# A change to a kernel

A Trainium2 kernel in raw Bass. Each change is traced through the code before it is run; then its result is given, and at the end why.

## The inputs

From the reference program:

~~~python
D_MODEL = 1024
BATCH = 1
SEQ = 256
DEPTH = 2
N_MIXERS = 2
MIX_WIDTH = 2 * D_MODEL
EPS = 1e-6
MEM_LEN = 256
MEM_HEADS = 4
MEM_WIDTH = MIX_WIDTH // 4
MEM_HEAD_DIM = MEM_WIDTH // MEM_HEADS
SSD_HEAD_DIM = 64
SSD_INNER = MIX_WIDTH - MEM_WIDTH
SSD_HEADS = SSD_INNER // SSD_HEAD_DIM
SSD_GROUPS = 4
SSD_HEADS_PER_GROUP = SSD_HEADS // SSD_GROUPS
SSD_STATE = 128
SSD_CONV = 4
SSD_CHUNK = 128
SSD_CONV_DIM = SSD_INNER + 2 * SSD_GROUPS * SSD_STATE
SSD_IN = SSD_INNER + SSD_CONV_DIM + SSD_HEADS + MEM_WIDTH
SB_HEAD_DIM = 128
SB_WIDTH = MIX_WIDTH - MEM_WIDTH
SB_HEADS = SB_WIDTH // SB_HEAD_DIM
SB_BLOCK = 128
SB_IN = 3 * SB_WIDTH + MEM_WIDTH
FFN_HIDDEN = ((-(-8 * D_MODEL // 3) + 255) // 256) * 256
N_SSD_LAYERS = (DEPTH + 1) // 2
N_SB_LAYERS = DEPTH // 2
kernel_name = "hybrid_ssd_stickbreak_memxattn_trunk"
~~~

The reference program's inputs, by name, type and shape:

~~~text
x: float32 [1, 256, 1024]
mem: float32 [1, 256, 1024]
mix_norm_g: float32 [2, 1024]
ffn_norm_g: float32 [2, 1024]
mem_norm_g: float32 [1024]
mem_w_kv: float32 [2, 1024, 1024]
mem_q_norm_g: float32 [2, 128]
mem_k_norm_g: float32 [2, 128]
ssd_w_in: float32 [1, 1024, 4632]
ssd_conv_w: float32 [1, 4, 2560]
ssd_conv_b: float32 [1, 2560]
ssd_dt_bias: float32 [1, 24]
ssd_a_log: float32 [1, 24]
ssd_d: float32 [1, 24]
ssd_norm_g: float32 [1, 1536]
ssd_w_out: float32 [1, 2048, 1024]
sb_w_in: float32 [1, 1024, 5120]
sb_q_norm_g: float32 [1, 128]
sb_k_norm_g: float32 [1, 128]
sb_w_out: float32 [1, 2048, 1024]
ffn_w_gate_up: float32 [2, 1024, 5632]
ffn_w_down: float32 [2, 2816, 1024]
~~~

## The kernel

This version passes the check below. Parts that the changes do not touch are left out, as marked.

~~~python
from contextlib import ExitStack
import concourse.bass as bass
from concourse import mybir
P = 128
SEQ, D, MEM = 256, 1024, 256
TOK = SEQ // P
KT = D // P
MIX = 2 * D
MEM_W = MIX // 4
MEM_HEADS = 4
INNER = MIX - MEM_W
GROUPS, STATE, HP = 4, 128, 64
HEADS = INNER // HP
HPG = HEADS // GROUPS
GW = INNER // GROUPS
CONV = 4
CONV_DIM = INNER + 2 * GROUPS * STATE
SB_HEADS = INNER // P
FFN = ((-(-8 * D // 3) + 255) // 256) * 256
EPS = 1e-6
FT = CONV_DIM // P
MT = MIX // P
HT = FFN // P
SCALE = float(P) ** -0.5
RING = 4
COLS = 512
UNIT_KT = 4
QM0 = INNER + CONV_DIM
DTQ = (HEADS + MEM_W) // 2
XB = INNER
# ... lines 31 to 37 left out
FFN_BLOCKS = FFN // 256
OUT0_ROWS = [12, 0, 14, 2, 4, 6, 8, 10]
OUT1_ROWS = [12, 14, 0, 2, 4, 6, 8, 10]
DOWN_ROWS = list(range(0, HT, 2))
# ... lines 42 to 49 left out
UNITS = U_DOWN1 + len(DOWN_ROWS)
U_SEG = 17
# ... lines 52 to 59 left out
GC = [(g, c) for g in range(GROUPS) for c in range(TOK)]
HEAD_NORMS = ["qm0", "km0", "km1", "qm1", "k0", "k1", "k2", "q0", "q1", "q2"]
PLAN = {u: [] for u in range(-1, UNITS)}
def _plan():
    def at(u, *steps):
        PLAN[u] += steps
    def block_end(name):
        names = [n for n, _, _ in IN0]
        if name in names:
            return U_IN0 + 2 * names.index(name) + 1
        return U_IN1 + 2 * [n for n, _, _ in IN1].index(name) + 1
    def input_transposes(u, p):
        at(u, *[("xT", p, t, h) for t in range(TOK) for h in range(2)])
    at(-1, ("par", 0))
    input_transposes(-1, 0)
    at(1, ("par", 1))
    at(4, ("dt",))
    at(6, ("cs",))
    at(7, ("hT", "qm0", 0), ("hT", "qm0", 1), ("memnorm",))
    at(8, ("csT",))
    for i, u in enumerate((2, 8, 10, 12, 14)):
        for h in range(2):
            at(u + h, ("xb", i, h))
            if i >= 3:
                continue
            at((u if i else 6) + h + 1, ("silu", i, h))
        if i == 0:
            at(7, ("memT", 0, 0), ("memT", 0, 1))
        elif i == 1:
            at(9, ("memT", 1, 0), ("memT", 1, 1))
        elif i == 2:
            at(11, ("Bn",))
        elif i == 3:
            at(12, ("G", 0), ("G", 1))
        if i >= 3:
            at(u + 1, ("xsn", i - 3, 0), ("xsn", i - 3, 1), ("silu", i, 0))
            if i == 3:
                at(u + 2, ("silu", i, 1))
    at(16, ("silu", 4, 1))
    at(17, ("xsn", 2, 0), ("xsn", 2, 1))
    at(17, ("hT", "km0", 0), ("hT", "km0", 1))
    for i in range(len(GC) + 2):
        if 1 <= i <= len(GC):
            at(U_SEG + i, ("seg", *GC[i - 1]), ("segm", *GC[i - 1]))
        if i >= 2:
            g, c = GC[i - 2]
            at(U_SEG + i, ("yd", g, c))
            at(U_SEG + i, ("yo", g) if c else ("st", g))
    def memory_attention(l, u_scores, u_p, u_o):
        for u, (hp, t) in zip(u_scores, [(0, 0), (0, 1), (1, 0), (1, 1)]):
            at(u, ("sc", l, hp, t))
            at(u + 1, ("pn", l, hp, t))
        for hp in range(2):
            at(u_p[2 * hp], ("pT", l, 2 * hp))
            at(u_p[2 * hp + 1], ("pT", l, 2 * hp + 1))
            at(u_o[hp], ("mo", l, hp))
        for steps in PLAN.values():
            if ("mo", l, 0) in steps and ("pT", l, 2) in steps:
                assert steps.index(("mo", l, 0)) < steps.index(("pT", l, 2))
# ... lines 119 to 123 left out
    at(31, *[("yT", j) for j in range(3, 6)])
    input_transposes(U_FFN0 - 1, 1)
    for l, u in ((0, U_FFN0), (1, U_FFN1)):
        for j in range(FFN_BLOCKS):
            at(u + 2 * j + 2, ("ffnT", l, j))
    input_transposes(U_IN1 - 1, 2)
    u = block_end("v0") + 1
    pairs = SB_HEADS // 2
    for i in range(pairs + 1):
        if i < pairs:
            at(u + 2 * i, ("z", 2 * i), ("z", 2 * i + 1))
            at(u + 2 * i + 1, ("zd", 2 * i), ("zd", 2 * i + 1))
        if i > 0:
            b = 2 * i - 1
            at(u + 2 * i, ("sps", b), ("C", b - 1), ("C", b))
            at(u + 2 * i + 1, ("O", b - 1), ("O", b))
    for n in ("qm1", "k0", "k1", "k2", "q0", "q1", "q2"):
        at(block_end(n) + 2, ("hT", n, 0), ("hT", n, 1))
    k = block_end("qm1") + 4
    memory_attention(1, (k, k + 2, k + 2, k + 4), (k + 5, k + 5, k + 8, k + 8), (k + 6, k + 12))
    for n in HEAD_NORMS:
        at(block_end("dtq1" if n == "qm0" else n) + 1, ("hn", n))
    input_transposes(U_FFN1 - 1, 3)
_plan()
NO_BANK = ("gate", "silu", "seg", "segm", "pn", "dt", "memnorm", "sps", "zd", "hn")
EARLY, MIDDLE = ("seg", "pn", "zd", "sps", "hn"), ("segm",)
USES = {s: i for i, s in enumerate(s for u in sorted(PLAN) for s in PLAN[u] if s[0] not in NO_BANK)}
NAT = {"B": ("xb", 0, 1), "qm0": ("hT", "qm0", 1), "C": ("xb", 1, 1), "xs0": ("xb", 2, 1),
       "xs1": ("xb", 3, 1), "xs2": ("xb", 4, 1), "km0": ("hT", "km0", 1), "km1": ("hT", "km1", 1)}
NAT.update({n: ("hT", n, 1) for n in ("qm1", "k0", "k1", "k2", "q0", "q1", "q2")})
NAT_ORDER = list(NAT)
assert HEAD_NORMS == [n for n in NAT_ORDER if n[0] in "kq"]
CONV_TILES = [12, 16, 0, 4, 8]
def trunk(nc, x, mem, mix_norm_g, ffn_norm_g, mem_norm_g, mem_w_kv, mem_q_norm_g, mem_k_norm_g,
          ssd_w_in, ssd_conv_w, ssd_conv_b, ssd_dt_bias, ssd_a_log, ssd_d, ssd_norm_g, ssd_w_out,
          sb_w_in, sb_q_norm_g, sb_k_norm_g, sb_w_out, ffn_w_gate_up, ffn_w_down, out):
    F, R, I32 = mybir.dt.float32, mybir.dt.float32r, mybir.dt.int32
    ACT, ALU, AX = mybir.ActivationFunctionType, mybir.AluOpType, mybir.AxisListType
    ctx = ExitStack()
    with ctx:
        def sb(name, shape, dt=F):
            return ctx.enter_context(nc.sbuf_tensor(name, shape, dt))
        def under(specs):
            guards = [nc.sbuf_tensor(*s) for s in specs]
            made = [g.__enter__() for g in guards]
            for g in reversed(guards):
                g.__exit__(None, None, None)
            return made
        UW = UNIT_KT * COLS
# ... lines 173 to 176 left out
        aT_lo = sb("aT_lo", [P, KT, SEQ], R)
        xr = sb("xr", [P, TOK, D])
        nat = [sb(f"nat{i}", [P, TOK, COLS]) for i in range(2)]
        sq = sb("sq", [P, D])
        hg2 = sb("hg", [P, 2, 4, P])
        hg = [hg2[:, i] for i in range(2)]
# ... lines 183 to 188 left out
        ROWS_A, ROWS_B = 80 + 20 + 8, 16 + 12 + 6
# ... lines 190 to 195 left out
        def cols(n):
            taken[0] += n
            return small[:, taken[0] - n:taken[0]]
# ... lines 199 to 214 left out
        bcT, xsT, bn, gm, xpad, xdte, seg = under(
            [("bcT", [P, 8, SEQ], F), ("xsT", [P, 4, SEQ], F), ("bn", [P, 4, P], F),
             ("gm", [P, GROUPS, 2, P], F), ("xpad", [P, 2, HPG, P], F), ("xdte", [P, GW], F),
             ("seg", [P, 2, HPG, P], F)])
# ... lines 219 to 225 left out
        mT_lo = sb("mT_lo", [P, KT, SEQ], R)
# ... lines 227 to 236 left out
        def qmT(l, h):
            return qmT0[:, h:h + 2, :] if l == 0 else hg[h // 2].rearrange("p (a b) t -> p a (b t)", a=2)
        acc = [[ctx.enter_context(nc.psum_tensor(f"acc{i}{j}", [P, COLS], F)) for j in range(2)]
               for i in range(2)]
        bank = [ctx.enter_context(nc.psum_tensor(f"bank{i}", [P, COLS], F)) for i in range(4)]
        cs_rows = nc.dram_tensor("cs_rows", (TOK * GROUPS, HPG * P), F, kind="Internal").ap()
        sems = {}
        def S(name):
            if name not in sems:
                sems[name] = ctx.enter_context(nc.semaphore(name))
            return sems[name]
        raw_landed = [S(f"raw_landed{i}") for i in range(RING)]
        hi_ready, lo_ready, unit_used = S("hi_ready"), S("lo_ready"), S("unit_used")
        acc_done = S("acc_done")
        acc_free = [S(f"acc_free{i}") for i in range(2)]
        bank_full = [S(f"bank_full{i}") for i in range(4)]
        bank_read = [S(f"bank_read{i}") for i in range(4)]
        def col_unit(w, c0, width, half):
            rows = w[half * UNIT_KT * P:(half + 1) * UNIT_KT * P, c0:c0 + width]
            return rows.rearrange("(t p) n -> p t n", p=P)
        def gate_up_unit(l, j, half):
            return [col_unit(ffn_w_gate_up[l], g * FFN + j * 256, 256, half) for g in range(2)]
        def row_unit(w, kt):
            return w[kt * P:(kt + 2) * P, :].rearrange("(t p) n -> p t n", p=P)
        SRC = []
        for name, c0, width in IN0:
# ... lines 263 to 271 left out
        LANDED = []
        for u, (src, _) in enumerate(SRC):
            LANDED.append((LANDED[u - RING] if u >= RING else 0) + 16 * (2 if isinstance(src, list) else 1))
        PIECES = [2 if u < 2 else 1 for u in range(UNITS)]
        def split_count(u, piece):
            return sum(PIECES[:u]) + piece + 1
        def piece_cols(u, piece):
            n = SRC[u][1] // PIECES[u]
            return slice(piece * n, (piece + 1) * n)
        def wait_landed(eng, u, piece):
            if piece == 0:
                eng.wait_ge(raw_landed[u % RING], LANDED[u])
            else:
                eng.wait_ge(S(f"raw_rest{u}"), 16)
        ENDS = {}
        for i, (name, _, width) in enumerate(IN0):
            ENDS[U_IN0 + 2 * i + 1] = ("block", A_IN0 + i, name, width)
        for i, (name, _, width) in enumerate(IN1):
# ... lines 290 to 300 left out
        def wait_acc(eng, u, j, rows_j=None):
            kind, a = ENDS[u][:2]
            if j == (3 if kind == "rows" else 1):
                eng.wait_ge(unit_used, u + 1)
            else:
                eng.wait_ge(acc_done, done_before[a] + j + 1)
        ROWS_AT = [A_OUT0, A_DOWN0, A_OUT1, A_DOWN1]
        MODE = {}
# ... lines 309 to 317 left out
        def wait_acc_read(eng, a, j):
            eng.wait_ge(acc_free[a % 2], col_free[a] - TOK + j + 1)
        def T(step):
            return bank[USES[step] % 4]
        def wait_full(eng, step):
            eng.wait_ge(bank_full[USES[step] % 4], USES[step] // 4 + 1)
        def wait_read(eng, step):
            eng.wait_ge(bank_read[USES[step] % 4], USES[step] // 4 + 1)
        def filled(step, ins):
            ins.then_inc(bank_full[USES[step] % 4], 1)
        def read(step, ins):
            ins.then_inc(bank_read[USES[step] % 4], 1)
        BLOCK_ACC = {n: A_IN0 + i for i, (n, _, _) in enumerate(IN0)}
        BLOCK_ACC.update({n: A_IN1 + i for i, (n, _, _) in enumerate(IN1)})
        def natb(name):
            return nat[NAT_ORDER.index(name) % 2]
        def each(ap, n):
            return ap.unsqueeze(2).broadcast_to([P, ap.shape[1], n])
        def whole(ap, k):
            return ap.unsqueeze(1).broadcast_to([P, k, ap.shape[1]])
        def heads_of(c, g, n=HPG, first=0):
            at = c * HEADS + g * HPG + first
            return slice(at, at + n)
        def conv_w(j, ft):
            return vcol[:, j * FT + ft:j * FT + ft + 1]
        def conv_b(ft):
            return vcol[:, 80 + ft:81 + ft]
        MIX_G = ROWS_A + ROWS_B
        XT_GAIN = [MIX_G, ROWS_A, MIX_G + KT, ROWS_A + KT, 100]
        NORM_G = ROWS_A + 16
        MQ, MK, SQ_, SK_ = ROWS_A + 28, ROWS_A + 30, ROWS_A + 32, ROWS_A + 33
        def xt_index(step):
            if step[0] == "memT":
                return 4 + 2 * step[1] + step[2]
            _, p, t, h = step
            return (0 if p == 0 else 4 + 4 * p) + 2 * t + h
        def weights(h):
            c = slice(0, SEQ) if h % 2 == 0 else slice(SEQ, SEQ + P)
            return lsb[:, h // 2 % 2 * 2:h // 2 % 2 * 2 + 2, c]
        SC_ORDER = [(l, hp, t) for l in range(2) for hp in range(2) for t in range(TOK)]
        block = ctx.enter_context(nc.Block())
        @block.sync
        def _(sp):
            def x_in(t):
                for h in range(2):
                    c = slice(h * COLS, (h + 1) * COLS)
                    sp.dma_start(xr[:, t, c], x[0, t * P:(t + 1) * P, c]).then_inc(S(f"x_landed{t}{h}"), 16)
            def cs_out():
                wait_read(sp, ("csT",))
                sp.dma_start(cs_rows.rearrange("k (h t) -> (k h) t", h=HPG),
                             vrow[0:TOK * HEADS, 2, :]).then_inc(S("cs_rows_written"), 16)
            def decays_in(i):
                g, c = GC[i]
                sp.wait_ge(S("cs_rows_written"), 16)
                if i >= 3:
                    wait_full(sp, ("yd", *GC[i - 3]))
                k = c * GROUPS + g
                sp.dma_start(segs[i % 3].rearrange("p h t -> p (h t)"),
                             cs_rows[k:k + 1, :].broadcast_to([P, HPG * P])).then_inc(S(f"decays_landed{i % 3}"), 16)
            def piece_in(u, piece):
                src, n = SRC[u]
                dst = raw[u][:, 0:n].rearrange("p (t n) -> p t n", t=UNIT_KT)
                kk = slice(piece * 2, piece * 2 + 2)
                sem = S(f"raw_rest{u}") if piece else raw_landed[u]
                sp.dma_start(dst[:, kk, :], src[:, kk, :]).then_inc(sem, 16)
            x_in(0)
            piece_in(0, 0)
            x_in(1)
            piece_in(0, 1)
            piece_in(1, 0)
            piece_in(1, 1)
            for u in range(2, UNITS):
                if u == RING + 3:
                    for t in range(TOK):
                        sp.dma_start(memn[:, t, :], mem[0, t * P:(t + 1) * P, :]).then_inc(S("mem_landed"), 16)
                src, n = SRC[u]
                if u >= RING:
                    sp.wait_ge(unit_used, u - RING + 1)
                srcs = src if isinstance(src, list) else [src]
                dst = raw[u % RING][:, 0:n].rearrange("p (t g n) -> p t g n", t=srcs[0].shape[1], g=len(srcs))
                for g, part in enumerate(srcs):
                    sp.dma_start(dst[:, :, g, :], part).then_inc(raw_landed[u % RING], 16)
                if u == 8 + RING:
                    cs_out()
                if U_SEG - 1 <= u - RING < U_SEG - 1 + len(GC):
                    decays_in(u - RING - U_SEG + 1)
# ... lines 404 to 451 left out
            def diag_mask(v):
                return nc.gpsimd.tensor_tensor(v, v, whole(tlt[:], 2), ALU.mult)
# ... lines 454 to 472 left out
        def _(act):
            made = [0]
            def link(ins):
                made[0] += 1
                ins.then_inc(S("act_seq"), 1)
                act.wait_ge(S("act_seq"), made[0])
            def f(out_, in_, func=ACT.Copy, **k):
                return nc.scalar.activation(out_, in_, func, **k)
            act.dma_start(vrow[0:16, 2, :], mix_norm_g.rearrange("l (f p) -> (l f) p", p=P)).then_inc(S("gain_landed"), 16)
            act.preload_act_table_set("natural_log_exp_and_others")
            split_at = [0]
            def split_piece(v, piece):
                c = piece_cols(v, piece)
                wait_landed(act, v, piece)
                f(hi[v % RING][:, c], raw[v % RING][:, c]).then_inc(hi_ready, 1)
            def split_to(u):
                while split_at[0] < min(u, UNITS):
                    for piece in range(PIECES[split_at[0]]):
                        split_piece(split_at[0], piece)
                    split_at[0] += 1
            def first_inputs():
                split_piece(0, 0)
                for h in range(2):
                    step_xT(("xT", 0, 0, h))
                split_piece(0, 1)
                for h in range(2):
                    step_xT(("xT", 0, 1, h))
                split_at[0] = 1
                split_to(3)
            ssq_sums = [0]
            def sum_squares(p, src):
                i = ssq_sums[0]
                for t in range(TOK):
                    f(sq[:], src[:, t, :], ACT.Square, accum_out=ssq_x[:, t:t + 1]).then_inc(S("x_ssq"), 1)
                    act.wait_ge(S("x_ssq"), TOK * i + t + 1)
                ssq_sums[0] += 1
            def end_block(u, a, name, width):
                rs = rstd_x[4 if name[1:2] == "m" and name[0] in "kv" else (0 if u < U_OUT0 else 2)]
                if name == "B":
                    act.wait_ge(S("rstd"), 1)
                if name == "km0":
                    act.wait_ge(S("rstd"), 2)
                if name == "qm1":
                    act.wait_ge(S("rstd"), 4)
                if name in NAT_ORDER and NAT_ORDER.index(name) >= 2:
                    wait_full(act, NAT[NAT_ORDER[NAT_ORDER.index(name) - 2]])
                for t in range(TOK):
                    wait_acc(act, u, t)
                    ps, r = acc[a % 2][t], rs[:, t:t + 1]
                    if name == "dtq0":
                        link(f(dtv[:, t * HEADS:(t + 1) * HEADS], ps[:, 0:HEADS], scale=r))
                        last = f(natb("qm0")[:, t, 0:width - HEADS], ps[:, HEADS:width], scale=r)
                    elif name == "dtq1":
                        last = f(natb("qm0")[:, t, DTQ - HEADS:MEM_W], ps[:, 0:width], scale=r)
# ... lines 527 to 538 left out
                if name in HEAD_NORMS:
# ... lines 540 to 542 left out
                    if i:
                        act.wait_ge(S("nat_normed"), i)
                    f(sq[:], natb(name)[:].rearrange("p t n -> p (t n)"), ACT.Square).then_inc(S("squares"), 1)
            def dt_scan():
                act.wait_ge(S("dt_biased"), 1)
                link(f(dta, dtv, ACT.Abs))
                link(f(dta, dta, ACT.Exp, scale=-1.0))
                f(dta, dta, ACT.Ln, bias=1.0).then_inc(S("dt_log"), 1)
                act.wait_ge(S("head_vectors_landed"), 48)
                f(alog_b, alog_b, ACT.Exp).then_inc(S("dt_log"), 1)
            def step_xT(step):
                i = xt_index(step)
                mem_ = step[0] == "memT"
                t, h = step[-2:]
                dst = (mT_hi if mem_ else aT_hi)[:, 4 * h:4 * h + 4, t * P:(t + 1) * P]
                act.wait_ge(S("hg"), i + 1)
                f(dst, hg[i % 2]).then_inc(S("aT_hi"), 1)
            def conv_first(i, h):
                step, n = ("xb", i, h), 2 * i + h
                ft = CONV_TILES[i] + 2 * h
                wait_full(act, step)
                if n == 0:
                    wait_read(act, ("par", 1))
                if n >= 2:
                    act.wait_ge(S("conv_silu"), n - 1)
                for q in range(2):
                    last = f(conv[n % 2][:, q, :], T(step)[:, q * SEQ:(q + 1) * SEQ], ACT.Identity,
                             scale=conv_w(3, ft + q), bias=conv_b(ft + q))
                last.then_inc(S("conv_first"), 1)
            def conv_silu(i, h):
                wait_read(act, ("xb", i, h))
                if i >= 3 and h == 0:
                    wait_full(act, ("xsn", i - 3, 1))
                dst = bcT[:, 4 * i + 2 * h:4 * i + 2 * h + 2, :] if i < 2 else xsT[:, 2 * h:2 * h + 2, :]
                f(dst, conv[h][:], ACT.Silu).then_inc(S("conv_silu"), 1)
            def steps(step):
                kind = step[0]
                if kind in ("xT", "memT"):
                    step_xT(step)
                elif kind == "dt":
                    dt_scan()
                elif kind == "memnorm":
                    act.wait_ge(S("mem_landed"), 32)
                    sum_squares(4, memn)
                elif kind == "cs":
                    wait_read(act, step)
                    f(dte, dte, ACT.Exp).then_inc(S("cs_exp"), 1)
                    f(ecs, cs[:, HEADS:2 * HEADS], ACT.Exp).then_inc(S("cs_exp"), 1)
                elif kind == "hT":
                    _, name, h = step
                    if name[:2] == "qm":
                        l = int(name[2])
                        dst, gain = qmT(l, 2 * h), vcol[:, MQ + l:MQ + l + 1]
                    elif name[:2] == "km":
                        l = int(name[2])
                        dst, gain = kmT[l][:, 2 * h:2 * h + 2, :], vcol[:, MK + l:MK + l + 1]
# ... lines 599 to 602 left out
                    wait_full(act, step)
                    read(step, f(dst.rearrange("p h t -> p (h t)"), T(step)[:], scale=gain))
                elif kind == "xb":
                    conv_first(step[1], step[2])
                elif kind == "silu":
                    conv_silu(step[1], step[2])
                elif kind == "xsn":
# ... lines 610 to 626 left out
                elif kind == "gate":
                    half = step[1]
                    if half == 0:
                        wait_acc_read(act, BLOCK_ACC["z0"], 1)
                        for t in range(TOK):
                            f(zs[:, t, 0:COLS], zs[:, t, 0:COLS], ACT.Silu).then_inc(S("z_silu"), 1)
                    for g in (2 * half, 2 * half + 1):
                        act.wait_ge(S("gated"), g + 1)
# ... lines 635 to 701 left out
            for u in range(-1, UNITS):
                if u == -1 or u in ENDS and ENDS[u][0] == "rows":
# ... lines 704 to 714 left out
                    if u == -1:
                        for t in range(TOK):
                            for h in range(2):
                                act.wait_ge(S(f"x_landed{t}{h}"), 16)
                        sum_squares(0, xr)
                    else:
# ... lines 721 to 748 left out
            for t in range(TOK):
                for h in range(2):
                    act.wait_ge(S("x_added"), 13 + 2 * t + h)
                    c = slice(h * COLS, (h + 1) * COLS)
                    act.dma_start(out[0, t * P:(t + 1) * P, c], xr[:, t, c]).then_inc(S("out_written"), 16)
            act.wait_ge(S("out_written"), 64)
        @block.vector
        def _(dve):
            made = [0]
            def link(ins):
                made[0] += 1
                ins.then_inc(S("dve_seq"), 1)
                dve.wait_ge(S("dve_seq"), made[0])
            v = nc.vector
            split_at = [0]
            def split_piece(w, piece):
                c = piece_cols(w, piece)
                dve.wait_ge(hi_ready, split_count(w, piece))
                v.tensor_tensor(lo[w % RING][:, c], raw[w % RING][:, c],
                                hi[w % RING][:, c].bitcast(F), ALU.subtract).then_inc(lo_ready, 1)
            def split_to(u):
                while split_at[0] < min(u, UNITS):
                    for piece in range(PIECES[split_at[0]]):
                        split_piece(split_at[0], piece)
                    split_at[0] += 1
            def rsqrt(dst, ssq, n, count, done, nth):
                a, h, t = v8[:, 0:n], h8[:, 0:n], t8[:, 0:n]
# ... lines 776 to 782 left out
                    last = v.scalar_tensor_tensor(dst, t, 1.5, dst, ALU.add, ALU.mult)
                    if i < 2:
                        link(last)
                last.then_inc(done, 1)
                dve.wait_ge(done, nth)
            def row_norm(p, i):
                dve.wait_ge(S("x_ssq"), TOK * i)
                rsqrt(rstd_x[p], ssq_x, 2, D, S("rstd"), i)
            def input_gain(step):
                h = step[-1]
                g0 = XT_GAIN[4 if step[0] == "memT" else step[1]] + 4 * h
                wait_full(dve, step)
                v.tensor_tensor(hg[h], T(step)[:].rearrange("p (k t) -> p k t", k=4),
                                each(vcol[:, g0:g0 + 4], P), ALU.mult).then_inc(S("hg"), 1)
            def input_lo(step):
                mem_, (t, h) = step[0] == "memT", step[-2:]
                sl = (slice(None), slice(4 * h, 4 * h + 4), slice(t * P, (t + 1) * P))
                dve.wait_ge(S("aT_hi"), xt_index(step) + 1)
                read(step, v.tensor_tensor((mT_lo if mem_ else aT_lo)[sl], hg[h],
                                           (mT_hi if mem_ else aT_hi)[sl].bitcast(F), ALU.subtract))
            def input_tile(first):
                halves = [first[:-1] + (h,) for h in range(2)]
                for step in halves:
                    input_gain(step)
                for step in halves:
                    input_lo(step)
            def first_inputs():
                input_gain(("xT", 0, 0, 0))
                input_gain(("xT", 0, 0, 1))
                split_piece(0, 0)
                input_lo(("xT", 0, 0, 0))
                wait_read(dve, ("xT", 0, 0, 0))
                input_gain(("xT", 0, 1, 0))
                split_piece(0, 1)
                input_lo(("xT", 0, 1, 0))
                input_lo(("xT", 0, 0, 1))
                wait_read(dve, ("xT", 0, 0, 1))
                input_gain(("xT", 0, 1, 1))
                input_lo(("xT", 0, 1, 1))
                split_at[0] = 1
                split_to(3)
            def steps(step):
                kind = step[0]
                if kind == "par" and step[1] == 0:
                    wait_full(dve, step)
                    read(step, v.tensor_copy(vcol[:, MIX_G:MIX_G + 16], T(step)[:, 0:16]))
                    wait_read(dve, step)
                elif kind == "par":
                    wait_full(dve, step)
                    link(v.tensor_copy(vcol[:, 0:ROWS_A], T(step)[:, 0:ROWS_A]))
                    read(step, v.tensor_copy(vcol[:, ROWS_A:ROWS_A + ROWS_B], T(step)[:, P:P + ROWS_B]))
                    wait_read(dve, step)
                    link(v.tensor_scalar(gq_scaled, vcol[:, SQ_:SQ_ + 1], SCALE, None, ALU.mult))
                elif kind == "memT" and step[2] == 0:
                    input_tile(step)
                elif kind == "memnorm":
                    row_norm(4, 2)
                elif kind == "dt":
                    dve.wait_ge(S("head_vectors_landed"), 48)
                    for t in range(TOK):
# ... lines 843 to 845 left out
                    dve.wait_ge(S("dt_log"), 2)
                    link(v.scalar_tensor_tensor(dt, dtv, 0.0, dta, ALU.max, ALU.add))
                    v.scalar_tensor_tensor(da.rearrange("p (t h) -> p t h", t=TOK),
                                           dt.rearrange("p (t h) -> p t h", t=TOK), -1.0,
                                           whole(alog_b, TOK), ALU.mult, ALU.mult).then_inc(S("da"), 1)
                elif kind == "cs":
# ... lines 852 to 854 left out
                    dve.wait_ge(S("cs_exp"), 2)
                    v.tensor_tensor(dte, dte, dt[:, 0:HEADS], ALU.mult).then_inc(S("dtdte"), 1)
                elif kind == "xb":
                    _, i, h = step
# ... lines 859 to 909 left out
                elif kind == "gate":
                    half = step[1]
                    if half == 0:
                        dve.wait_ge(S("z_silu"), TOK)
                    wait_acc_read(dve, BLOCK_ACC[("z1", "z2")[half]], 1)
                    dve.wait_ge(S("y_whole"), 2 * half + 2)
                    for g in (2 * half, 2 * half + 1):
                        s = slice(g * GW, (g + 1) * GW)
                        v.tensor_tensor(y[:, :, s], y[:, :, s], zs[:, :, s], ALU.mult).then_inc(S("gated"), 1)
                    dve.wait_ge(S("y_ssq"), TOK * 2 * (half + 1))
                    ryh = ry[:, 4 * half:4 * half + 4]
                    rsqrt(ryh, ssqy[:, 4 * half:4 * half + 4], 4, GW, S("y_rstd"), half + 1)
# ... lines 922 to 994 left out
            def head_norm(name):
                i = HEAD_NORMS.index(name)
                dve.wait_ge(S("squares"), i + 1)
                link(v.reduce_sum(ssq8, sq[:].rearrange("p (h n) -> p h n", n=P), axis=AX.X))
                rsqrt(r8, ssq8, 8, P, S("head_rstd"), i + 1)
                b = natb(name)[:].rearrange("p t (h n) -> p (t h) n", n=P)
                v.tensor_tensor(b, b, each(r8, P), ALU.mult).then_inc(S("nat_normed"), 1)
            for u in range(-1, UNITS):
                if u == -1:
                    steps(("par", 0))
# ... lines 1005 to 1018 left out
                            input_tile(("xT", i, t, 0))
# ... lines 1020 to 1043 left out
                for step in PLAN[u]:
                    if step[0] not in EARLY + MIDDLE:
                        steps(step)
        @block.tensor
        def _(pe):
            mm = nc.tensor.matmul
            def begin(step):
                i = USES[step]
                if i >= 4:
                    pe.wait_ge(bank_read[i % 4], i // 4)
                return bank[i % 4]
            def tr(dst, src):
                return nc.tensor.transpose(dst, src, ident[:])
            def products(ps, stat_hi, stat_lo, mov_hi, mov_lo, first, last):
                mm(ps, stat_hi, mov_lo, start=first, stop=False)
                mm(ps, stat_hi, mov_hi, start=False, stop=False)
                return mm(ps, stat_lo, mov_hi, start=False, stop=last)
            def wait_acc_free(a, j):
                b = a - 2
                if b < 0:
                    return
                if b in MODE:
                    _, i, t = MODE[b]
                    pe.wait_ge(S("x_added"), 4 * i + 2 * t + j + 1)
                else:
                    wait_acc_read(pe, b, j)
            def col_products(u, a, half, t, width, act_hi, act_lo):
                s = u % RING
                if half == 0:
                    wait_acc_free(a, t)
                per = UNIT_KT // PIECES[u]
                for k in range(UNIT_KT):
                    if k % per == 0:
                        pe.wait_ge(lo_ready, split_count(u, k // per))
                    kt = half * UNIT_KT + k
                    tt, w = slice(t * P, (t + 1) * P), slice(k * width, (k + 1) * width)
                    last = products(acc[a % 2][t][:, 0:width], act_hi[:, kt, tt], act_lo[:, kt, tt],
                                    hi[s][:, w], lo[s][:, w], kt == 0, kt == KT - 1)
                return last
            def row_products(u, a, kt0, t, first, final, act_hi, act_lo):
                s = u % RING
                pe.wait_ge(lo_ready, split_count(u, 0))
                for h in range(2):
                    if first:
                        wait_acc_free(a + t, h)
                    for k in range(2):
                        tt, w = slice(t * P, (t + 1) * P), slice(k * D + h * COLS, k * D + (h + 1) * COLS)
                        last = products(acc[(a + t) % 2][h][:], act_hi[:, kt0 + k, tt], act_lo[:, kt0 + k, tt],
                                        hi[s][:, w], lo[s][:, w], first and k == 0, final and k == 1)
                    if final and (t, h) != (1, 1):
                        last.then_inc(acc_done, 1)
                return last
            def steps(step):
                kind = step[0]
                if kind in NO_BANK:
                    return
                b = begin(step)
# ... lines 1101 to 1109 left out
                elif kind == "xT":
                    _, p, t, h = step
                    if p == 0:
                        pe.wait_ge(S(f"x_landed{t}{h}"), 16)
                    else:
                        pe.wait_ge(S("x_added"), 4 * (p - 1) + 2 * t + h + 1)
# ... lines 1116 to 1129 left out
                elif kind == "hT":
                    _, name, h = step
                    pe.wait_ge(S("nat_normed"), HEAD_NORMS.index(name) + 1)
                    for q in range(2):
                        for t in range(TOK):
# ... lines 1135 to 1186 left out
                elif kind == "sc":
                    _, l, hp, t = step
                    for h in range(2):
                        wait_read(pe, ("hT", f"km{l}", h))
                        wait_read(pe, ("hT", f"qm{l}", h))
                    for h in range(2):
                        hh = 2 * hp + h
# ... lines 1194 to 1218 left out
                elif kind == "z":
                    h = step[1]
                    for n in ("k", "q"):
                        wait_read(pe, ("hT", f"{n}{h // 4}", h % 4 // 2))
                    mm(b[:, 0:SEQ], kT[:, h, 0:P], qT[:, h, :], start=True, stop=True)
                    last = mm(b[:, SEQ:SEQ + P], kT[:, h, P:SEQ], qT[:, h, P:SEQ], start=True, stop=True)
                elif kind == "C":
# ... lines 1226 to 1229 left out
                    n = SEQ if h % 2 == 0 else P
                    c = slice(0, SEQ) if h % 2 == 0 else slice(SEQ, SEQ + P)
                    sums_ = b[:, 0:2 * n].rearrange("p (h t) -> p h t", t=n)
                    for i, part in enumerate(sp_parts):
                        last = mm(sums_, tgt_r[:], part[:, :, c], start=(i == 0), stop=(h % 2 == 1 and i == 1))
                    if h % 2 == 0:
                        for i, part in enumerate(sp_parts):
# ... lines 1237 to 1240 left out
                    pe.wait_ge(S("w_masked"), h // 2 * 2 + 2)
                    if h % 4 == 0:
                        wait_acc_read_all(BLOCK_ACC[f"v{h // 4}"])
                    mm(b[:, 0:SEQ], vn[:, 0, h * P:(h + 1) * P], w[:, 0:SEQ], start=True, stop=False)
                    last = mm(b[:, P:SEQ], vn[:, 1, h * P:(h + 1) * P], w[:, SEQ:SEQ + P], start=False, stop=True)
                filled(step, last)
            def wait_acc_read_all(a):
                for t in range(TOK):
                    wait_acc_read(pe, a, t)
            def inputs_ready(p, t):
                for h in range(2):
                    wait_read(pe, ("memT", t, h) if p == 4 else ("xT", p, t, h))
            def column_phase(u0, a0, p, widths, memory=()):
                for i, width in enumerate(widths):
                    u, a = u0 + 2 * i, a0 + i
                    operand = (mT_hi, mT_lo) if i in memory else (aT_hi, aT_lo)
                    if p == i == 0:
                        for half in range(2):
                            for t in range(TOK):
                                wait_read(pe, ("xT", 0, t, half))
                                last = col_products(u + half, a, half, t, width, *operand)
                                if half == 1 and t == 0:
                                    last.then_inc(acc_done, 1)
                            last.then_inc(unit_used, 1)
                            for step in PLAN[u + half]:
                                steps(step)
                        continue
                    if i == 0:
                        inputs_ready(p, 0)
                        col_products(u, a, 0, 0, width, *operand)
                        for h in range(2):
                            steps(("xT", p, 1, h))
                        col_products(u + 1, a, 1, 0, width, *operand).then_inc(acc_done, 1)
                        inputs_ready(p, 1)
                        col_products(u, a, 0, 1, width, *operand).then_inc(unit_used, 1)
                        for step in PLAN[u]:
                            steps(step)
                        col_products(u + 1, a, 1, 1, width, *operand).then_inc(unit_used, 1)
                        for step in PLAN[u + 1]:
                            steps(step)
                        continue
                    if memory and i == min(memory):
                        for t in range(TOK):
                            inputs_ready(4, t)
                    for half in range(2):
                        last = col_products(u + half, a, half, 0, width, *operand)
                        if half == 1:
                            last.then_inc(acc_done, 1)
                        col_products(u + half, a, half, 1, width, *operand).then_inc(unit_used, 1)
                        for step in PLAN[u + half]:
                            steps(step)
            def row_phase(u0, a0, p, rows, needs, act_hi, act_lo):
                def part(i, t):
                    return row_products(u0 + i, a0, rows[i], t, i == 0, i == len(rows) - 1, act_hi, act_lo)
                n = len(rows)
                for i in range(n - 2):
                    for step in needs(rows[i]):
                        wait_read(pe, step)
                    part(i, 0)
                    part(i, 1).then_inc(unit_used, 1)
                    for step in PLAN[u0 + i]:
                        steps(step)
                for i in (n - 2, n - 1):
                    for step in needs(rows[i]):
                        wait_read(pe, step)
                    part(i, 0)
                part(n - 2, 1).then_inc(unit_used, 1)
                for h in range(2 if p else 0):
                    steps(("xT", p, 0, h))
                part(n - 1, 1).then_inc(unit_used, 1)
            def keep_warm(n):
                for _ in range(n):
                    mm(acc[1][0][:, 0:P], ones[:], ones[:], start=True, stop=True)
            pe.wait_ge(S("ones_made"), 1)
            keep_warm(7)
            for step in PLAN[-1]:
                steps(step)
                if step == ("xT", 0, 0, 1):
                    keep_warm(4)
            keep_warm(2)
            column_phase(U_IN0, A_IN0, 0, [b[2] for b in IN0], [i for i, b in enumerate(IN0) if b[0][1:2] == "m"])
            row_phase(U_OUT0, A_OUT0, 1, OUT0_ROWS,
                      lambda kt: [("mo", 0, (kt - 12) // 2)] if kt >= 12 else [("yT", kt // 2)], oT_hi0, oT_lo0)
            column_phase(U_FFN0, A_FFN0, 1, [COLS] * FFN_BLOCKS)
            row_phase(U_DOWN0, A_DOWN0, 2, DOWN_ROWS, lambda kt: [("ffnT", 0, kt // 2)], uT_hi, uT_lo)
            column_phase(U_IN1, A_IN1, 2, [b[2] for b in IN1])
            row_phase(U_OUT1, A_OUT1, 3, OUT1_ROWS,
                      lambda kt: [("mo", 1, (kt - 12) // 2)] if kt >= 12 else [("O", kt), ("O", kt + 1)],
                      oT_hi1, oT_lo1)
            column_phase(U_FFN1, A_FFN1, 3, [COLS] * FFN_BLOCKS)
            row_phase(U_DOWN1, A_DOWN1, None, DOWN_ROWS, lambda kt: [("ffnT", 1, kt // 2)], uT_hi, uT_lo)
_INS = ["x", "mem", "mix_norm_g", "ffn_norm_g", "mem_norm_g", "mem_w_kv", "mem_q_norm_g", "mem_k_norm_g",
        "ssd_w_in", "ssd_conv_w", "ssd_conv_b", "ssd_dt_bias", "ssd_a_log", "ssd_d", "ssd_norm_g", "ssd_w_out",
        "sb_w_in", "sb_q_norm_g", "sb_k_norm_g", "sb_w_out", "ffn_w_gate_up", "ffn_w_down"]
def kernel(**inputs):
# ... lines 1336 to 1340 left out
    for name in _INS:
        a = np.ascontiguousarray(inputs[name])
        arrays[f"in_{name}"] = a
        args.append(nc.dram_tensor(f"in_{name}", a.shape, mybir.dt.from_np(a.dtype), kind="ExternalInput").ap())
    out = nc.dram_tensor("out", (1, SEQ, D), mybir.dt.float32, kind="ExternalOutput").ap()
# ... lines 1346 to 1348 left out
~~~

## The check

Each version is built for the chip and then run in the instruction-level simulator with its race detector on. The run must end, and the outputs must be finite and agree with the reference within bounds. A version can fail by a data race, a semaphore race, a deadlock, NaN or inf, wrong values, a read of memory that it has not written, or a refusal by the build. The simulator fills memory that was never written with NaN and refuses most reads of bytes that still belong to an earlier tile.

## Change 1, to the kernel above

~~~diff
--- before.py
+++ after.py
@@ -71,15 +71,17 @@
     def input_transposes(u, p):
         at(u, *[("xT", p, t, h) for t in range(TOK) for h in range(2)])
     at(-1, ("par", 0))
-    input_transposes(-1, 0)
+    at(-1, *[("xT", 0, t, h) for h in range(2) for t in range(TOK)])
     at(1, ("par", 1))
     at(4, ("dt",))
     at(6, ("cs",))
-    at(7, ("hT", "qm0", 0), ("hT", "qm0", 1), ("memnorm",))
+    at(7, ("hT", "qm0", 0), ("hT", "qm0", 1))
+    at(8, ("memsq",))
+    at(12, ("memnorm",))
     at(8, ("csT",))
     for i, u in enumerate((2, 8, 10, 12, 14)):
         for h in range(2):
-            at(u + h, ("xb", i, h))
+            at(u + (h if i else 3 * h), ("xb", i, h))
             if i >= 3:
                 continue
             at((u if i else 6) + h + 1, ("silu", i, h))
@@ -145,7 +147,7 @@
         at(block_end("dtq1" if n == "qm0" else n) + 1, ("hn", n))
     input_transposes(U_FFN1 - 1, 3)
 _plan()
-NO_BANK = ("gate", "silu", "seg", "segm", "pn", "dt", "memnorm", "sps", "zd", "hn")
+NO_BANK = ("gate", "silu", "seg", "segm", "pn", "dt", "memsq", "memnorm", "sps", "zd", "hn")
 EARLY, MIDDLE = ("seg", "pn", "zd", "sps", "hn"), ("segm",)
 USES = {s: i for i, s in enumerate(s for u in sorted(PLAN) for s in PLAN[u] if s[0] not in NO_BANK)}
 NAT = {"B": ("xb", 0, 1), "qm0": ("hT", "qm0", 1), "C": ("xb", 1, 1), "xs0": ("xb", 2, 1),
@@ -350,7 +352,7 @@
             if step[0] == "memT":
                 return 4 + 2 * step[1] + step[2]
             _, p, t, h = step
-            return (0 if p == 0 else 4 + 4 * p) + 2 * t + h
+            return 2 * h + t if p == 0 else 4 + 4 * p + 2 * t + h
         def weights(h):
             c = slice(0, SEQ) if h % 2 == 0 else slice(SEQ, SEQ + P)
             return lsb[:, h // 2 % 2 * 2:h // 2 % 2 * 2 + 2, c]
@@ -358,10 +360,9 @@
         block = ctx.enter_context(nc.Block())
         @block.sync
         def _(sp):
-            def x_in(t):
-                for h in range(2):
-                    c = slice(h * COLS, (h + 1) * COLS)
-                    sp.dma_start(xr[:, t, c], x[0, t * P:(t + 1) * P, c]).then_inc(S(f"x_landed{t}{h}"), 16)
+            def x_in(t, h):
+                c = slice(h * COLS, (h + 1) * COLS)
+                sp.dma_start(xr[:, t, c], x[0, t * P:(t + 1) * P, c]).then_inc(S(f"x_landed{t}{h}"), 16)
             def cs_out():
                 wait_read(sp, ("csT",))
                 sp.dma_start(cs_rows.rearrange("k (h t) -> (k h) t", h=HPG),
@@ -380,12 +381,10 @@
                 kk = slice(piece * 2, piece * 2 + 2)
                 sem = S(f"raw_rest{u}") if piece else raw_landed[u]
                 sp.dma_start(dst[:, kk, :], src[:, kk, :]).then_inc(sem, 16)
-            x_in(0)
-            piece_in(0, 0)
-            x_in(1)
-            piece_in(0, 1)
-            piece_in(1, 0)
-            piece_in(1, 1)
+            for half in range(2):
+                for t in range(TOK):
+                    x_in(t, half)
+                    piece_in(half, t)
             for u in range(2, UNITS):
                 if u == RING + 3:
                     for t in range(TOK):
@@ -492,13 +491,15 @@
                     split_at[0] += 1
             def first_inputs():
                 split_piece(0, 0)
-                for h in range(2):
-                    step_xT(("xT", 0, 0, h))
+                step_xT(("xT", 0, 0, 0))
                 split_piece(0, 1)
-                for h in range(2):
-                    step_xT(("xT", 0, 1, h))
-                split_at[0] = 1
-                split_to(3)
+                split_piece(1, 0)
+                step_xT(("xT", 0, 1, 0))
+                step_xT(("xT", 0, 0, 1))
+                split_piece(1, 1)
+                step_xT(("xT", 0, 1, 1))
+                split_at[0] = 2
+                split_to(4)
             ssq_sums = [0]
             def sum_squares(p, src):
                 i = ssq_sums[0]
@@ -581,8 +582,9 @@
                     step_xT(step)
                 elif kind == "dt":
                     dt_scan()
-                elif kind == "memnorm":
+                elif kind == "memsq":
                     act.wait_ge(S("mem_landed"), 32)
+                    act.wait_ge(S("nat_normed"), 1)
                     sum_squares(4, memn)
                 elif kind == "cs":
                     wait_read(act, step)
@@ -792,13 +794,13 @@
                 h = step[-1]
                 g0 = XT_GAIN[4 if step[0] == "memT" else step[1]] + 4 * h
                 wait_full(dve, step)
-                v.tensor_tensor(hg[h], T(step)[:].rearrange("p (k t) -> p k t", k=4),
+                v.tensor_tensor(hg[xt_index(step) % 2], T(step)[:].rearrange("p (k t) -> p k t", k=4),
                                 each(vcol[:, g0:g0 + 4], P), ALU.mult).then_inc(S("hg"), 1)
             def input_lo(step):
                 mem_, (t, h) = step[0] == "memT", step[-2:]
                 sl = (slice(None), slice(4 * h, 4 * h + 4), slice(t * P, (t + 1) * P))
                 dve.wait_ge(S("aT_hi"), xt_index(step) + 1)
-                read(step, v.tensor_tensor((mT_lo if mem_ else aT_lo)[sl], hg[h],
+                read(step, v.tensor_tensor((mT_lo if mem_ else aT_lo)[sl], hg[xt_index(step) % 2],
                                            (mT_hi if mem_ else aT_hi)[sl].bitcast(F), ALU.subtract))
             def input_tile(first):
                 halves = [first[:-1] + (h,) for h in range(2)]
@@ -808,19 +810,21 @@
                     input_lo(step)
             def first_inputs():
                 input_gain(("xT", 0, 0, 0))
-                input_gain(("xT", 0, 0, 1))
                 split_piece(0, 0)
                 input_lo(("xT", 0, 0, 0))
+                split_piece(0, 1)
+                input_gain(("xT", 0, 1, 0))
                 wait_read(dve, ("xT", 0, 0, 0))
-                input_gain(("xT", 0, 1, 0))
-                split_piece(0, 1)
+                input_gain(("xT", 0, 0, 1))
                 input_lo(("xT", 0, 1, 0))
+                wait_read(dve, ("xT", 0, 1, 0))
+                input_gain(("xT", 0, 1, 1))
+                split_piece(1, 0)
                 input_lo(("xT", 0, 0, 1))
-                wait_read(dve, ("xT", 0, 0, 1))
-                input_gain(("xT", 0, 1, 1))
+                split_piece(1, 1)
                 input_lo(("xT", 0, 1, 1))
-                split_at[0] = 1
-                split_to(3)
+                split_at[0] = 2
+                split_to(4)
             def steps(step):
                 kind = step[0]
                 if kind == "par" and step[1] == 0:
@@ -1067,12 +1071,12 @@
                     pe.wait_ge(S("x_added"), 4 * i + 2 * t + j + 1)
                 else:
                     wait_acc_read(pe, b, j)
-            def col_products(u, a, half, t, width, act_hi, act_lo):
+            def col_products(u, a, half, t, width, act_hi, act_lo, ks=range(UNIT_KT)):
                 s = u % RING
-                if half == 0:
+                if half == 0 and ks[0] == 0:
                     wait_acc_free(a, t)
                 per = UNIT_KT // PIECES[u]
-                for k in range(UNIT_KT):
+                for k in ks:
                     if k % per == 0:
                         pe.wait_ge(lo_ready, split_count(u, k // per))
                     kt = half * UNIT_KT + k
@@ -1250,20 +1254,28 @@
             def inputs_ready(p, t):
                 for h in range(2):
                     wait_read(pe, ("memT", t, h) if p == 4 else ("xT", p, t, h))
+            def first_block(u, a, width, act_hi, act_lo):
+                wait_read(pe, ("xT", 0, 0, 0))
+                col_products(u, a, 0, 0, width, act_hi, act_lo, (0, 1))
+                steps(("xT", 0, 0, 1))
+                col_products(u, a, 0, 0, width, act_hi, act_lo, (2, 3))
+                steps(("xT", 0, 1, 1))
+                wait_read(pe, ("xT", 0, 1, 0))
+                col_products(u, a, 0, 1, width, act_hi, act_lo).then_inc(unit_used, 1)
+                for step in PLAN[u]:
+                    steps(step)
+                wait_read(pe, ("xT", 0, 0, 1))
+                col_products(u + 1, a, 1, 0, width, act_hi, act_lo).then_inc(acc_done, 1)
+                wait_read(pe, ("xT", 0, 1, 1))
+                col_products(u + 1, a, 1, 1, width, act_hi, act_lo).then_inc(unit_used, 1)
+                for step in PLAN[u + 1]:
+                    steps(step)
             def column_phase(u0, a0, p, widths, memory=()):
                 for i, width in enumerate(widths):
                     u, a = u0 + 2 * i, a0 + i
                     operand = (mT_hi, mT_lo) if i in memory else (aT_hi, aT_lo)
                     if p == i == 0:
-                        for half in range(2):
-                            for t in range(TOK):
-                                wait_read(pe, ("xT", 0, t, half))
-                                last = col_products(u + half, a, half, t, width, *operand)
-                                if half == 1 and t == 0:
-                                    last.then_inc(acc_done, 1)
-                            last.then_inc(unit_used, 1)
-                            for step in PLAN[u + half]:
-                                steps(step)
+                        first_block(u, a, width, *operand)
                         continue
                     if i == 0:
                         inputs_ready(p, 0)
@@ -1313,11 +1325,11 @@
                     mm(acc[1][0][:, 0:P], ones[:], ones[:], start=True, stop=True)
             pe.wait_ge(S("ones_made"), 1)
             keep_warm(7)
-            for step in PLAN[-1]:
-                steps(step)
-                if step == ("xT", 0, 0, 1):
-                    keep_warm(4)
-            keep_warm(2)
+            steps(("par", 0))
+            steps(("xT", 0, 0, 0))
+            keep_warm(6)
+            steps(("xT", 0, 1, 0))
+            keep_warm(4)
             column_phase(U_IN0, A_IN0, 0, [b[2] for b in IN0], [i for i, b in enumerate(IN0) if b[0][1:2] == "m"])
             row_phase(U_OUT0, A_OUT0, 1, OUT0_ROWS,
                       lambda kt: [("mo", 0, (kt - 12) // 2)] if kt >= 12 else [("yT", kt // 2)], oT_hi0, oT_lo0)
~~~

### Trace

1. Hunks in order.
 - `_plan`: PLAN[-1] becomes par0, xT000, xT010, xT001, xT011 (digits p, t, h). `memnorm` splits into `memsq` (unit 8) and `memnorm` (unit 12). xb(0,1) moves from unit 3 to unit 5.
 - `NO_BANK` gains `memsq`.
 - `xt_index` for p = 0 becomes 2h+t.
 - SP interleaves the x quarters with the pieces of units 0 and 1.
 - ACT `first_inputs` is reordered and ends with `split_to(4)`. `memsq` gains a wait on `nat_normed`.
 - DVE uses `hg[xt_index % 2]`, and its `first_inputs` is reordered.
 - PE: `col_products` takes `ks`, `first_block` is new, and the warm-up changes.

2. Bank numbers. USES gives par0=0, xT000=1, xT010=2, xT001=3, xT011=4, so the banks are 0,1,2,3,0. PE issues par0, xT000, xT010, then in `first_block` xT001 and xT011: the same order. xT011 in bank 0 calls `pe.wait_ge(bank_read[i % 4], i // 4)`, i.e. bank_read[0] >= 1, which par0's copy gives. Its reader waits for bank_full[0] >= 2. par1 is next unless lines 119-123 add earlier bank steps; in bank 1 it needs xT000's read.

3. Sequence of `hg` and `aT_hi`. Indices are xT000=0, 010=1, 001=2, 011=3. DVE gains run 000, 010, 001, 011; ACT `step_xT` runs the same order, waiting for hg >= 1,2,3,4. `input_lo` waits for aT_hi >= 1, 2, 3, 4 in turn. Counts and buffers agree: hg[0], hg[1], hg[0], hg[1]. For memT (4+2t+h) and p >= 1 (4+4p+2t+h) the parity is h, so the later buffers are the same as before.

4. Can gain(001) overwrite hg[0] while it is being read? ACT's read of hg[0] is covered because lo(000) waited for aT_hi >= 1. DVE's own read is covered by `wait_read(dve, ("xT", 0, 0, 0))`. For gain(011) on hg[1], lo(010) waited for aT_hi >= 2 and `wait_read(dve, ("xT", 0, 1, 0))` follows. The next writer of hg[0] is memT(0,0)'s gain. Its `wait_full` follows PE transposes issued after PE's `wait_read(pe, ("xT", 0, 0, 1))`, so lo(001) is finished. xT011 gets the same cover for hg[1].

5. Split counters. ACT raises hi_ready for (0,0), (0,1), (1,0), (1,1): 1 to 4. DVE waits for and raises lo_ready in that same order. `split_count` gives 1,2 for unit 0 and 3,4 for unit 1. Units 2 and 3 give 5 and 6. Slot 3 is a first use in the ring, so no `unit_used` is needed. For unit 4, `wait_landed` sees a DMA issued only after `unit_used` >= 1. The pieces' semaphores are still raw_landed[0], raw_landed[1], raw_rest0 and raw_rest1, one DMA each at start.

6. Is there a cycle at the start?
 - DVE does gain000, split00, lo000, split01, gain010, then waits for 000's read and for xT001 to be full.
 - PE reaches xT001 after 000's read and lo_ready >= 1, both already given.
 - PE's k=2,3 part waits for lo_ready >= 2, given by split01. Then it issues xT011.
 - PE waits for 010's read. DVE lo010 needs aT_hi >= 2, which ACT gives after split00, xT000, split01 and split10; those need only DMAs and hg >= 2.
 - DVE gain011 finds its bank filled. split10 needs hi_ready 3, already given. lo001 needs aT_hi 3, given after hg 3. split11 needs hi_ready 4. ACT xT011 needs hg 4, already raised by gain011.
 Every wait is met; no cycle.

7. `first_block` arithmetic. `kt == 0` starts acc[0][0] at k=0; the k=2,3 part continues with start False. The transposes between go to bank3 and bank0, other PSUM tensors of a full bank each. The Trainium skill's PSUM page limits bit clearing to the bank written, so the open group survives. Half 1 ends with kt=7. t=1 gets k=0..3 and then half 1. `acc_done` rises after (half 1, t=0) and `unit_used` after t=1 of each half; as before, end_block's waits fit. The aT reads for half 0, t=0 need only 000, for t=1 only 010. `wait_read` on 001 precedes half 1's t=0 products, and `wait_read` on 011 its t=1 products. `keep_warm` writes acc[1][0], unused by block 0, and block 1 starts over it.

8. xb(0,1) at unit 5. `dt` holds no bank, so with the printed steps it stays use 7 in bank 3. Its source nat[0] is rewritten at block C's end, unit 7, after `wait_full(act, NAT["B"])`; PE fills it at unit 5, so neither a race nor a cycle. conv[1] is first used there. silu(0,1) at unit 8 comes later in `_plan`, and conv_first(1,1) at unit 9 waits for conv_silu >= 2. At unit 4, `dt` on ACT and DVE needs nothing from xb(0,1). The DVE xb body is partly left out.

9. `memsq` and `sq`. ACT writes `sq` at unit 8 while DVE's head_norm(qm0) reads it at unit 6. `act.wait_ge(S("nat_normed"), 1)` closes this: that increment follows the reduction. DVE's norm runs on `squares` >= 1 from unit 5, so no cycle. mem_landed comes from SP at u=7, independent of unit 8.

10. `memnorm` at 12. x_ssq reaches 4 at unit 8, and `row_norm(4, 2)` waits for 4. ssq_x is free to write at 8 because block B made ACT wait for rstd >= 1. The next sum_squares comes after km0, where ACT waits for rstd >= 2. The head norm of km0 at unit 16 and hT km0 at 17 put km0's end at 15, after 12. So rstd_x[4] is made in time.

11. Does moving the DVE wait expose memn to an alias written between units 8 and 12? At unit 9 DVE's memT(1,0) lo waits for aT_hi, raised by ACT after memsq, whose sums ACT itself awaited. DVE is therefore ordered behind the memn read from unit 9 on, and PE still needs memn until then. Allocation and Pool lines are left out, so that part stays unjudged.

12. New kinds in the chains. PE returns on NO_BANK. DVE has no memsq branch and ACT no longer has a memnorm branch. DVE's guarded `memT` branch already lets h=1 fall past it, but the chain ends are left out.

13. Forecast: no fault found in the printed lines. The riskiest access is gain(001) overwriting hg[0] in the reordered start, closed by `wait_read(dve, ("xT", 0, 0, 0))` and the aT_hi wait in lo(000). The square write into `sq` is closed by the new `nat_normed` wait. A pass is expected.

Verdict before the run: it passes the check (chance of passing: 86 in 100).

### Result

The version passed the check. It also gave the right result on a Trainium2 chip.

## Why change 1 passed

A near version read memory that it had not written, or went out of bounds:

~~~text
RuntimeError: Attempt to read data for sbuf tensor hg (id: 24) accessed memory that's uninitialized
~~~

From that version to this one:

~~~diff
--- before.py
+++ after.py
@@ -795,5 +795,5 @@
                 g0 = XT_GAIN[4 if step[0] == "memT" else step[1]] + 4 * h
                 wait_full(dve, step)
-                v.tensor_tensor(hg[h], T(step)[:].rearrange("p (k t) -> p k t", k=4),
+                v.tensor_tensor(hg[xt_index(step) % 2], T(step)[:].rearrange("p (k t) -> p k t", k=4),
                                 each(vcol[:, g0:g0 + 4], P), ALU.mult).then_inc(S("hg"), 1)
             def input_lo(step):
@@ -801,5 +801,5 @@
                 sl = (slice(None), slice(4 * h, 4 * h + 4), slice(t * P, (t + 1) * P))
                 dve.wait_ge(S("aT_hi"), xt_index(step) + 1)
-                read(step, v.tensor_tensor((mT_lo if mem_ else aT_lo)[sl], hg[h],
+                read(step, v.tensor_tensor((mT_lo if mem_ else aT_lo)[sl], hg[xt_index(step) % 2],
                                            (mT_hi if mem_ else aT_hi)[sl].bitcast(F), ALU.subtract))
             def input_tile(first):
~~~

The fragile place is the handover of `hg` from DVE to ACT. ACT's `step_xT` picks its buffer with `hg[i % 2]`, where `i = xt_index(step)`. The change makes that index `2 * h + t` for `p == 0`, and DVE's new `first_inputs` issues the gains in the order 000, 010, 001, 011, with indices 0, 1, 2, 3. The new `hg[xt_index(step) % 2]` puts them in buffers 0, 1, 0, 1, which are the ones ACT reads.

In the near version DVE wrote and read `hg[h]`. The gain of `("xT", 0, 1, 0)` then went to `hg[0]` and raised `hg` to 2. ACT's wait `i + 1` = 2 was met, and ACT read `hg[1]`, which among the gains only the later h = 1 ones would write. The message names tensor `hg` as uninitialized but not the instruction; ACT's read for that step is the likely one.

The old index `2t + h` had parity h, so `hg[h]` and `hg[i % 2]` were the same buffer; memT and later phases keep that parity.

Reuse of the buffers is held by the `aT_hi` wait in `input_lo` and by `wait_read(dve, ("xT", 0, 0, 0))` and `wait_read(dve, ("xT", 0, 1, 0))`. The deciding rule comes from the code: a semaphore count says that a gain is done, not which buffer it filled.

The trace in hindsight. The forecast was right. Step 3 decided it: indices 0 to 3 give `hg[0], hg[1], hg[0], hg[1]` on the DVE side, in ACT's order. Step 4 closed the reuse of both buffers. Steps 8, 9 and 10 took the unit numbers of the block ends from `_plan` offsets, since the lines that define IN0 are left out. The simulator pass settles for this schedule the doubts of steps 8, 11 and 12: the partly unprinted DVE xb body, aliases of `memn`, and the ends of the kind chains. The chip result is reported separately and was also right.

To carry over. When a change renumbers steps that select one of two buffers by parity, compute the buffer of every step for the writer and for each reader on the other engine; a matching semaphore count does not show that they use the same buffer.
